# A change to a kernel

A Trainium2 kernel in raw Bass for eight cores. Each change is traced through the code before it is run; then its result is given, and at the end why.

## The inputs

From the reference program:

~~~python
D_MODEL = 1024
BATCH = 8
SEQ = 2048
DEPTH = 1
CHUNK = 64
D_RNN = D_MODEL // 2
RNN_BLOCKS = 8
RNN_BLOCK_W = D_RNN // RNN_BLOCKS
RNN_CONV_W = 4
RG_C = 8.0
ATT_HEAD_DIM = 64
D_ATT = D_MODEL // 2
N_ATT_HEADS = D_ATT // ATT_HEAD_DIM
LOOKBACK = 8
BAND = (LOOKBACK + 1) * CHUNK
REL_CLIP = 128
D_MIX = D_RNN + D_ATT
D_IN = 2 * D_RNN + 3 * D_ATT
D_FF = 2816
FFN_CONV_W = 3
EPS = 1e-6
ADA_SCALE = 0.5
NEG_INF = -1e30
kernel_name = "hybrid_rglru_chunkattn_convffn_adaln"
def setup_inputs(seed: int = 0) -> dict:
    key = jax.random.key(seed)
    ks = jax.random.split(key, 24)
    f32 = jnp.float32
    nrm = lambda k, shape, s: jax.random.normal(k, shape, f32) * s
    u = jax.random.uniform(ks[12], (DEPTH, D_RNN), f32, 0.9, 0.999)
    return {
        "x": nrm(ks[0], (BATCH, SEQ, D_MODEL), 1.0),
        "c": nrm(ks[1], (BATCH, D_MODEL), 1.0),
        "ada_w": nrm(ks[2], (DEPTH, D_MODEL, 6 * D_MODEL), ADA_SCALE * D_MODEL ** -0.5),
        "ada_b": nrm(ks[3], (DEPTH, 6 * D_MODEL), 0.02),
        "norm1_g": 1.0 + nrm(ks[4], (DEPTH, D_MODEL), 0.02),
        "w_in": nrm(ks[5], (DEPTH, D_MODEL, D_IN), D_MODEL ** -0.5),
        "rnn_conv_w": nrm(ks[6], (DEPTH, RNN_CONV_W, D_RNN), RNN_CONV_W ** -0.5),
        "rnn_conv_b": nrm(ks[7], (DEPTH, D_RNN), 0.02),
        "rg_wa": nrm(ks[8], (DEPTH, RNN_BLOCKS, RNN_BLOCK_W, RNN_BLOCK_W), RNN_BLOCK_W ** -0.5),
        "rg_ba": nrm(ks[9], (DEPTH, D_RNN), 0.02),
        "rg_wx": nrm(ks[10], (DEPTH, RNN_BLOCKS, RNN_BLOCK_W, RNN_BLOCK_W), RNN_BLOCK_W ** -0.5),
        "rg_bx": nrm(ks[11], (DEPTH, D_RNN), 0.02),
        "rg_lambda": jnp.log(u) - jnp.log1p(-u),
        "rel_bias": nrm(ks[13], (DEPTH, N_ATT_HEADS, 2 * REL_CLIP + 1), 0.5),
        "w_out": nrm(ks[14], (DEPTH, D_MIX, D_MODEL), D_MIX ** -0.5),
        "norm2_g": 1.0 + nrm(ks[15], (DEPTH, D_MODEL), 0.02),
        "w_up": nrm(ks[16], (DEPTH, D_MODEL, 2 * D_FF), D_MODEL ** -0.5),
        "ffn_conv_w": nrm(ks[17], (DEPTH, FFN_CONV_W, 2 * D_FF), FFN_CONV_W ** -0.5),
        "ffn_conv_b": nrm(ks[18], (DEPTH, 2 * D_FF), 0.02),
        "w_down": nrm(ks[19], (DEPTH, D_FF, D_MODEL), D_FF ** -0.5),
        "final_g": 1.0 + nrm(ks[20], (D_MODEL,), 0.02),
    }
~~~

## The kernel

This version passes the check below. Parts that the changes do not touch are left out, as marked.

~~~python
import contextlib
import numpy as np
import concourse.bass as bass
import concourse.mybir as mybir
from concourse.bass_utils import run_bass_kernel_spmd
F32 = mybir.dt.float32
BF16 = mybir.dt.bfloat16
ALU = mybir.AluOpType
AF = mybir.ActivationFunctionType
S = 2048
D = 1024
NCORE = 8
DFF = 2816
NFC = DFF // 128
EPS = 1e-6
NU = 4
B0 = 16512
SB_END = 229344
LAG = 3
TR = {0: (0, 1), 1: (0, 3), 2: (0, 5), 3: (0, 7), 4: (0, 7), 5: (2, 7), 6: (4, 7), 7: (6, 7)}
INP = [(p, mc, t) for p in (0, 1) for t in range(4) for mc in range(4)]
INP += [(p, mc, t) for p in (2, 3) for mc in range(4) for t in range(4)]
INP += [(4, t16, t16 // 4) for t16 in range(16)]
N_IN = len(INP)
def evicted_by_act(n):
    p = INP[n][0]
    if p == 0:
        return n % 2 == 0
    if p == 1:
        return True
    return n % 4 != 3
EV_A = list(np.cumsum([evicted_by_act(n) for n in range(N_IN)]))
EV_V = list(np.cumsum([not evicted_by_act(n) for n in range(N_IN)]))
def mixed_order():
    out, ia, ib, piece = [], 0, 0, 4
    while ia < 40 or ib < 48:
        if ia < 40 and (ib == 48 or ia * 48 <= ib * 36):
            out.append(("R", ia // 10, ia % 10))
            ia += 1
        else:
            out.append(("I", 32 + ib, 0))
            ib += 1
# ... lines 43 to 46 left out
MIX = mixed_order()
def att_steps():
    out = []
    for c in range(4):
        for qt in range(4):
            js = [4] + [j for j in (0, 1, 2, 3, 5, 6, 7) if 4 * qt - 4 + j >= 0]
            for idx, j in enumerate(js):
                tlo, thi = TR[j]
                out.append(dict(c=c, qt=qt, u=c * 4 + qt, gkb=4 * qt - 4 + j, tlo=tlo, nco=(thi - tlo + 1) * 64,
                                q0=qt * 512 + tlo * 64, d0=(tlo - 2 * j + 8) * 64, first=idx == 0, last=idx == len(js) - 1))
    return out
ATT = att_steps()
N_ATT = len(ATT)
def build_program():
    nc = bass.Bass("TRN2", target_bir_lowering=False)
    def din(name, shape):
        return nc.dram_tensor(name, list(shape), F32, kind="ExternalInput").ap()
    xT = din("xT", [D, S])
    cT = din("cT", [128, 8])
    ada_w = din("ada_w", [D, 6 * D])
    ada_bT = din("ada_bT", [128, 48])
    n1g = din("n1g", [128, 8])
    n2g = din("n2g", [128, 8])
    nfg = din("nfg", [128, 8])
    w_in = din("w_in", [D, 2560])
    cw = din("cw", [128, 16])
# ... lines 73 to 85 left out
    x2d = nc.dram_tensor("x2d", [D, S], F32, kind="Internal").ap()
    outT = nc.dram_tensor("outT", [D, S], F32, kind="ExternalOutput").ap()
    ada_v = ada_w.rearrange("(kc p) n -> p kc n", p=128)
    win_v = w_in.rearrange("(kc p) n -> p kc n", p=128)
    wout_v = w_out.rearrange("(kc p) n -> p kc n", p=128)
    off = [B0]
    def alloc(name, shape, dt, at=None):
        nbytes = int(np.prod(shape[1:])) * (4 if dt == F32 else 2)
        if at is None:
            at = off[0]
            off[0] += (nbytes + 31) // 32 * 32
            assert off[0] <= SB_END, (name, off[0])
        return nc.alloc_sbuf_tensor_at(name, list(shape), dt, offset=at)
    prm = alloc("prm", [128, 576], F32)
    pc = [0]
    def pslot(n):
        pc[0] += n
        assert pc[0] <= 576
        return prm[:, pc[0] - n:pc[0]]
    p_c, p_adab, p_mod = pslot(8), pslot(48), pslot(48)
    p_n1g, p_n2g, p_nfg = pslot(8), pslot(8), pslot(8)
    p_gm1, p_gm2 = pslot(8), pslot(8)
    p_cw, p_cb, p_ba, p_bx, p_lam, p_cl = pslot(16), pslot(4), pslot(4), pslot(4), pslot(4), pslot(4)
    p_tmp, p_fcw, p_fcb = pslot(8), pslot(132), pslot(44)
    sh1, sc1, g1m = p_mod[:, 0:8], p_mod[:, 8:16], p_mod[:, 16:24]
    sh2, sc2, g2m = p_mod[:, 24:32], p_mod[:, 32:40], p_mod[:, 40:48]
    ones_bf = alloc("ones_bf", [128, 128], BF16)
    LOW0 = off[0]
    c_bf = alloc("c_bf", [128, 8], BF16)
    ident_bf = alloc("ident_bf", [128, 128], BF16)
    wabd = alloc("wabd", [128, 512], BF16)
    wxbd = alloc("wxbd", [128, 512], BF16)
    Etab = alloc("Etab", [128, 8, 640], BF16)
    STAGE0 = off[0]
    xfull = alloc("xfull", [128, 8, 2048], F32)
    xrp = alloc("xrp", [128, 4, 2056], BF16, at=STAGE0)
    gg = alloc("gg", [128, 4, 2048], BF16, at=STAGE0 + 16448)
    qs = alloc("qs", [128, 4, 2048], BF16, at=STAGE0 + 16448 + 16384)
    ks = alloc("ks", [128, 4, 2048], BF16, at=STAGE0 + 16448 + 32768)
    off[0] = STAGE0 + 16448 + 49152
    hy = alloc("hy", [128, 8, 2048], BF16)
    vt = alloc("vt", [128, 16, 512], BF16)
    TMP0 = off[0]
    t_acc = alloc("t_acc", [128, 1024], F32)
    t_xcb = [alloc("t_xcb%d" % i, [128, 1024], BF16) for i in range(2)]
    t_A = [alloc("t_A%d" % i, [128, 1024], F32) for i in range(2)]
    t_B = [alloc("t_B%d" % i, [128, 1024], F32) for i in range(2)]
    t_C = [alloc("t_C%d" % i, [128, 1024], F32) for i in range(2)]
    rstd = alloc("rstd", [128, 2048], F32, at=TMP0)
    sqb = [alloc("sqb%d" % i, [128, 2048], BF16, at=TMP0 + 8192 + 4096 * i) for i in range(2)]
    wring = [alloc("wring%d" % i, [128, 8, 512], BF16) for i in range(3)]
    pbuf = [alloc("pbuf%d" % i, [128, 2, 512], BF16) for i in range(4)]
    rden = alloc("rden", [128, 512], F32, at=TMP0)
    aring = [alloc("aring%d" % i, [128, 8, 512], BF16) for i in range(2)]
    h2 = alloc("h2", [128, 8, 2048], BF16, at=STAGE0 + 32832)
    x2t = [alloc("x2t%d" % i, [128, 8, 512], F32, at=STAGE0 + 98368 + 16384 * i) for i in range(3)]
    sq2 = [alloc("sq2_%d" % i, [128, 512], BF16, at=STAGE0 + 65600 + 1024 * i) for i in range(2)]
    rstd2 = [alloc("rstd2_%d" % i, [128, 512], F32, at=STAGE0 + 65600 + 2048 + 2048 * i) for i in range(2)]
    ntmp = [alloc("ntmp%d" % i, [128, 512], F32, at=STAGE0 + 65600 + 6144 + 2048 * i) for i in range(4)]
    uring = [alloc("uring%d" % i, [128, 8, 256], BF16, at=LOW0 + 4096 * i) for i in range(NU)]
    gbuf = alloc("gbuf", [128, NFC, 2048], BF16, at=STAGE0 + 65600)
    CA0 = STAGE0 + 65600 + 90112
    ca0 = [[alloc("ca0_%d%d" % (i, k), [128, 1024], F32, at=CA0 + 4096 * (2 * i + k)) for k in range(2)] for i in range(2)]
    ca1 = [alloc("ca1_%d" % k, [128, 1024], F32, at=CA0 + 4096 * (4 + k)) for k in range(2)]
    WD1 = LOW0 + 4096 * NU
    WD2 = CA0 + 24576
    assert WD2 == STAGE0 + 180288 and WD2 + 3 * 5632 <= SB_END and WD1 + 5 * 5632 <= STAGE0 + 32832
    wdt = [alloc("wdt%d" % m, [128, NFC, 128], BF16, at=WD2 + 5632 * m if m < 3 else WD1 + 5632 * (m - 3)) for m in range(8)]
    x2f = [alloc("x2f%d" % i, [128, 8, 512], F32, at=STAGE0 + 32832 + 16384 * i) for i in range(2)]
    sq3 = [alloc("sq3_%d" % i, [128, 512], BF16, at=LOW0 + 1024 * i) for i in range(2)]
    rstd3 = [alloc("rstd3_%d" % i, [128, 512], F32, at=LOW0 + 2048 + 2048 * i) for i in range(2)]
    psum = nc.alloc_psum_tensor("psum", [128, 4096], F32)
    psv = psum.rearrange("p (b n) -> p b n", n=512)
    def bank(i, n=512, c0=0):
        return psum[:, i * 512 + c0:i * 512 + c0 + n]
    def banks2(i):
        return psum[:, i * 512:i * 512 + 1024]
    stack = contextlib.ExitStack()
    def sem(name):
        return stack.enter_context(nc.semaphore("s_" + name))
    prm_in, wg_in, tab_in = sem("prm_in"), sem("wg_in"), sem("tab_in")
    x_in = [sem("x_in%d" % i) for i in range(8)]
    w_in_s = [sem("w_in%d" % i) for i in range(3)]
    a_in = [sem("a_in%d" % i) for i in range(2)]
    x2_in = [sem("x2_in%d" % i) for i in range(3)]
    x2_st = [sem("x2_st%d" % i) for i in range(4)]
    u_in = [sem("u_in%d" % i) for i in range(NU)]
    wd_in = [sem("wd_in%d" % i) for i in range(8)]
    xf_in = [[sem("xf_in%d_%d" % (i, k)) for k in range(2)] for i in range(2)]
    out_st = [sem("out_st%d" % i) for i in range(2)]
    cst, c_rdy, gate_rdy, mod_v, gm1_r, xn = (sem(n) for n in ("cst", "c_rdy", "gate_rdy", "mod_v", "gm1_r", "xn"))
    a_pre, sq1, rs1, h1 = (sem(n) for n in ("a_pre", "sq1", "rs1", "h1"))
    n1_mm, mod_mm, in_mm, in_a, in_v = (sem(n) for n in ("n1_mm", "mod_mm", "in_mm", "in_a", "in_v"))
    cv_a, cv_v, xc, rg_mm, rg_t, rg_i, rg_a, rg_sq = (sem(n) for n in ("cv_a", "cv_v", "xc", "rg_mm", "rg_t", "rg_i", "rg_a", "rg_sq"))
    gx, rb, hs, a2, yr = (sem(n) for n in ("gx", "rb", "hs", "a2", "yr"))
    etm, qk_mm, ex, pv_mm, rd, ya = (sem(n) for n in ("etm", "qk_mm", "ex", "pv_mm", "rd", "ya"))
    gm2_r, out_mm, x2v, sq2s, n2_mm, rs2, nt, h2s = (
        sem(n) for n in ("gm2_r", "out_mm", "x2v", "sq2s", "n2_mm", "rs2", "nt", "h2s"))
    up_mm, ci, cm1, cm, si, gmul = (sem(n) for n in ("up_mm", "ci", "cm1", "cm", "si", "gmul"))
    dn_mm, dv, fsq, f_mm, rsf, fsc_v, fsc_a, fsc_p = (
        sem(n) for n in ("dn_mm", "dv", "fsq", "f_mm", "rsf", "fsc_v", "fsc_a", "fsc_p"))
    NP = [(kind, i) for kind, n in (("ada", 4), ("win", 5), ("wout", 2)) for i in range(n)]
    piece_no = {k: n for n, k in enumerate(NP)}
    piece_src = {"ada": ada_v, "win": win_v, "wout": wout_v}
    def w_slot(kind, i):
        n = piece_no[kind, i]
        return n % 3, 16 * (n // 3 + 1)
    def w_free(pe_side, n):
        kind, i = NP[n - 3]
        if kind == "ada":
            pe_side.wait_ge(mod_mm, i + 1)
        else:
            pe_side.wait_ge(in_mm, 16 * (i + 1))
    def sp_program(h):
        for dst, src in ((p_c, cT), (p_adab, ada_bT), (p_n1g, n1g), (p_cw, cw), (p_cb, cb), (p_ba, rba), (p_bx, rbx),
                         (p_lam, rlam), (p_n2g, n2g), (p_nfg, nfg), (p_fcw, fcw), (p_fcb, fcb)):
            h.dma_start(out=dst, in_=src[:, :]).then_inc(prm_in, 16)
        for kc in range(8):
            h.dma_start(out=xfull[:, kc, :], in_=xT[kc * 128:(kc + 1) * 128, :]).then_inc(x_in[kc], 16)
        h.wait_ge(pv_mm, N_ATT)
        h.wait_ge(ya, 16)
        h.wait_ge(yr, 8)
        def load_x(t):
            for m in range(8):
                h.dma_start(out=x2t[t % 3][:, m, :], in_=xT[m * 128:(m + 1) * 128, t * 512:(t + 1) * 512]).then_inc(x2_in[t % 3], 16)
        for t in range(3):
            load_x(t)
        for t in range(4):
            for m in range(8):
                h.wait_ge(x2v, 8 * t + m + 1)
                h.dma_start(out=x2d[m * 128:(m + 1) * 128, t * 512:(t + 1) * 512], in_=x2t[t % 3][:, m, :]).then_inc(x2_st[t], 16)
            if t == 0:
                h.wait_ge(nt, 8)
                h.wait_ge(x2_st[0], 128)
                load_x(3)
        def load_x2(t):
            h.wait_ge(x2_st[t], 128)
            for m in range(8):
                h.dma_start(out=x2f[t % 2][:, m, :], in_=x2d[m * 128:(m + 1) * 128, t * 512:(t + 1) * 512]).then_inc(xf_in[t % 2][m // 4], 16)
        h.wait_ge(up_mm, 8 * NFC)
        load_x2(0)
        load_x2(1)
        for t in range(4):
            for m in range(8):
                if m % 4 == 3:
                    h.wait_ge(fsc_p, 2 * t + m // 4 + 1)
                else:
                    h.wait_ge(fsc_v, 6 * t + m - m // 4 + 1)
                h.dma_start(out=outT[m * 128:(m + 1) * 128, t * 512:(t + 1) * 512], in_=x2f[t % 2][:, m, :]).then_inc(out_st[t % 2], 16)
# ... lines 235 to 239 left out
    def pool_program(h):
        issued = [0]
        def issue_pieces(upto):
            while issued[0] < min(upto, len(NP)):
                n = issued[0]
                if n >= 3:
                    w_free(h, n)
                kind, i = NP[n]
                h.dma_start(out=wring[n % 3][:], in_=piece_src[kind][:, :, i * 512:(i + 1) * 512]).then_inc(w_in_s[n % 3], 16)
                issued[0] += 1
        def issue_a(i):
            if i >= 6:
                h.wait_ge(mod_mm, i - 1)
            else:
                h.wait_ge(h1, 16)
            h.dma_start(out=aring[i % 2][:], in_=ada_v[:, :, i * 512:(i + 1) * 512]).then_inc(a_in[i % 2], 16)
# ... lines 256 to 260 left out
        issue_a(5)
        h.dma_start(out=ident_bf[:], in_=ident[:, :]).then_inc(tab_in, 16)
        h.dma_start(out=Etab[:], in_=tbias.rearrange("h p n -> p h n")).then_inc(tab_in, 16)
        for what, j, k in MIX:
            if what == "R" and k in (2, 5):
# ... lines 266 to 268 left out
                if c >= 2:
                    h.wait_ge(hs, c if hf == 0 else c - 1)
                    h.wait_ge(yr, c - 1)
                h.tensor_tensor(t_B[hf][:], t_A[hf][:], t_A[hf][:], ALU.mult).then_inc(a2, 1)
            elif what == "R" and k in (8, 9):
                hf = k - 8
                c = 2 * j + hf
# ... lines 276 to 278 left out
                g = gg[:, j, hf * 1024:(hf + 1) * 1024]
                h.tensor_tensor(g, g, t_B[hf][:], ALU.mult).then_inc(yr, 1)
            elif what == "M" and j + 2 < 12:
                issue_a(j + 2)
            elif what == "I" and j in (48, 64):
                issue_pieces(issued[0] + 1)
        h.wait_ge(pv_mm, N_ATT)
        un = [0]
        def issue_u(upto):
            while un[0] < min(upto, NFC):
                n = un[0]
                if n >= NU:
                    h.wait_ge(up_mm, 8 * (n - NU + 1))
                h.dma_start(out=uring[n % NU][:].rearrange("p k n -> p (k n)"), in_=wup[n]).then_inc(u_in[n % NU], 16)
                un[0] += 1
        def issue_d(m):
            h.dma_start(out=wdt[m][:].rearrange("p k n -> p (k n)"), in_=wdn[m]).then_inc(wd_in[m], 16)
        issue_u(NU)
        for t in range(4):
            for m in range(8):
                i = 8 * t + m
                if m == 0:
                    h.wait_ge(rs2, 2 * t + 2)
                if i >= 4:
                    h.wait_ge(h2s, i - 3)
                h.wait_ge(x2v, i + 1)
                h.tensor_tensor(ntmp[i % 4][:], x2t[t % 3][:, m, :], rstd2[t % 2][:], ALU.mult).then_inc(nt, 1)
            if t == 2:
                for m in range(3):
                    issue_d(m)
        def gate(f, half):
            k = 2 * f + half
            h.wait_ge(si, k + 1)
            h.wait_ge(cm, 4 * f + 2 + half + 1)
            if f == 0 and half == 0:
                h.wait_ge(h2s, 32)
                for t in range(4):
                    h.wait_ge(x2_st[t], 128)
            h.tensor_tensor(gbuf[:, f, half * 1024:(half + 1) * 1024], ca0[f % 2][half][:], ca1[half][:], ALU.mult).then_inc(gmul, 1)
        h.wait_ge(out_mm, 32)
        for f in range(NFC):
            gate(f, 0)
# ... lines 321 to 324 left out
        for t in range(4):
            for m in (3, 7):
                h.wait_ge(fsc_a, 2 * t + m // 4 + 1)
                h.wait_ge(rsf, 2 * t + 2)
                x = x2f[t % 2][:, m, :]
                h.tensor_tensor(x, x, rstd3[t % 2][:], ALU.mult).then_inc(fsc_p, 1)
    def pe_program(h):
        h.wait_ge(cst, 1)
        def mod_piece(i, slot, ready, landed, at):
            h.wait_ge(landed, at)
            if i >= 1:
                h.wait_ge(mod_v, i)
            for jj in range(4):
                j = i * 4 + jj
                for kc in range(8):
                    ins = h.matmul(bank(3, 1, j), slot[:, kc, jj * 128:(jj + 1) * 128], c_bf[:, kc:kc + 1], start=kc == 0, stop=kc == 7)
            ins.then_inc(mod_mm, 1)
# ... lines 342 to 372 left out
        for what, j, k in MIX:
# ... lines 374 to 397 left out
        h.wait_ge(rg_i, 8)
        h.wait_ge(tab_in, 32)
        h.wait_ge(etm, 16)
        def scores(k):
            g = ATT[k]
            c, nco, sb = g["c"], g["nco"], 4 * (k % 2)
            if k >= 2:
                h.wait_ge(ex, k - 1)
            for e in range(2):
                pr = slice(e * 64, (e + 1) * 64)
                h.matmul(bank(sb + e, nco), ks[pr, c, g["gkb"] * 128:(g["gkb"] + 1) * 128], qs[pr, c, g["q0"]:g["q0"] + nco], start=True, stop=False)
            for e in range(2):
                ins = h.matmul(bank(sb + e, nco), ident_bf[:], Etab[:, 2 * c + e, g["d0"]:g["d0"] + nco], start=False, stop=True)
            ins.then_inc(qk_mm, 1)
        def values(k):
            g = ATT[k]
            c, nco, u = g["c"], g["nco"], g["u"]
            ob, db = (2, 3) if u % 2 == 0 else (6, 7)
            h.wait_ge(ex, k + 1)
            if g["first"] and u >= 2:
                h.wait_ge(ya, u - 1)
            c0 = g["tlo"] * 64
            for e in range(2):
                pr = slice(e * 64, (e + 1) * 64)
                hh = 2 * c + e
                h.matmul(psum[pr, ob * 512 + c0:ob * 512 + c0 + nco], vt[:, g["gkb"], hh * 64:(hh + 1) * 64], pbuf[k % 4][:, e, 0:nco],
                         start=g["first"], stop=g["last"])
            for e in range(2):
                pr = slice(e * 64, (e + 1) * 64)
                ins = h.matmul(psum[pr, db * 512 + c0:db * 512 + c0 + nco], ones_bf[:, 0:64], pbuf[k % 4][:, e, 0:nco],
                               start=g["first"], stop=g["last"])
            ins.then_inc(pv_mm, 1)
        for k in range(N_ATT + LAG):
            if k < N_ATT:
                scores(k)
            if k >= LAG:
                values(k - LAG)
        h.wait_ge(ya, 16)
        h.wait_ge(yr, 8)
        def n2_sum(i):
            t, m = i // 8, i % 8
            h.wait_ge(sq2s, i + 1)
            if m == 0 and t >= 2:
                h.wait_ge(rs2, 2 * (t - 2) + 1)
            h.matmul(bank(6 + t % 2), ones_bf[:], sq2[i % 2][:], start=m == 0, stop=m == 7).then_inc(n2_mm, 1)
        for i in range(2):
            slot, at = w_slot("wout", i)
            h.wait_ge(w_in_s[slot], at)
        for t in range(4):
            for m in range(8):
                g = t * 8 + m
                slot, at = w_slot("wout", m // 4)
                mo = (m % 4) * 128
                if g >= 6:
                    h.wait_ge(x2v, g - 5)
                for kc in range(8):
                    y = gg[:, kc, t * 512:(t + 1) * 512] if kc < 4 else hy[:, kc, t * 512:(t + 1) * 512]
                    ins = h.matmul(bank(g % 6), wring[slot][:, kc, mo:mo + 128], y, start=kc == 0, stop=kc == 7)
                ins.then_inc(out_mm, 1)
                if g >= 2:
                    n2_sum(g - 2)
        def up_tile(f, part, t):
            for kc in range(8):
                ins = h.matmul(bank(4 * part + t), uring[f % NU][:, kc, part * 128:(part + 1) * 128], h2[:, kc, t * 512:(t + 1) * 512],
                               start=kc == 0, stop=kc == 7)
            ins.then_inc(up_mm, 1)
        h.wait_ge(u_in[0], 16)
        for part in range(2):
            for t in range(3):
                if part == 0 and t == 0:
                    h.wait_ge(h2s, 8)
                    h.wait_ge(x2v, 31)
                elif part == 0 and t == 1:
                    h.wait_ge(h2s, 16)
                    h.wait_ge(x2v, 32)
                elif part == 0:
                    h.wait_ge(h2s, 24)
                up_tile(0, part, t)
            if part == 0:
                n2_sum(30)
                n2_sum(31)
        h.wait_ge(h2s, 32)
        up_tile(0, 0, 3)
        up_tile(0, 1, 3)
        for f in range(1, NFC):
            h.wait_ge(u_in[f % NU], 16 * (f // NU + 1))
            for part in range(2):
                h.wait_ge(cm, 4 * (f - 1) + 2 * part + 2)
                for t in range(4):
                    up_tile(f, part, t)
        def last_sum(i):
            t, m = i // 8, i % 8
            h.wait_ge(fsq, i + 1)
            if m == 0 and t >= 2:
                h.wait_ge(rsf, 2 * (t - 2) + 1)
            h.matmul(bank(6 + t % 2), ones_bf[:], sq3[i % 2][:], start=m == 0, stop=m == 7).then_inc(f_mm, 1)
        def down_part(dg, ka, kb):
            t, m = dg // 8, dg % 8
            for kc in range(ka, kb):
                ins = h.matmul(bank(dg % 6), wdt[m][:, kc, :], gbuf[:, kc, t * 512:(t + 1) * 512], start=kc == 0, stop=kc == NFC - 1)
            if kb == NFC:
                ins.then_inc(dn_mm, 1)
# ... lines 500 to 520 left out
    def act_program(h):
        h.wait_ge(prm_in, 192)
        h.activation(p_tmp, p_c, AF.Tanh, scale=0.5).then_inc(a_pre, 1)
        h.activation(p_cl, p_lam, AF.Exp, scale=-1.0).then_inc(a_pre, 1)
        h.wait_ge(a_pre, 2)
        h.activation(p_cl, p_cl, AF.Ln, bias=1.0).then_inc(a_pre, 1)
        for kc in range(8):
            h.wait_ge(x_in[kc], 16)
            if kc >= 2:
                h.wait_ge(n1_mm, kc - 1)
            h.activation(sqb[kc % 2][:], xfull[:, kc, :], AF.Square).then_inc(sq1, 1)
        h.wait_ge(n1_mm, 8)
        h.activation(rstd[:], psum[:, 2048:4096], AF.Ln, bias=EPS, scale=1.0 / D).then_inc(rs1, 1)
        h.wait_ge(rs1, 1)
        h.activation(rstd[:], rstd[:], AF.Exp, scale=-0.5).then_inc(rs1, 1)
        for hf in range(2):
            hs_ = slice(hf * 1024, (hf + 1) * 1024)
            for kc in range(8):
                h.wait_ge(xn, 8 * hf + kc + 1)
                if hf == 0 and kc == 0:
                    h.wait_ge(mod_v, 4)
                h.activation(hy[:, kc, hs_], xfull[:, kc, hs_], AF.Identity, bias=sh1[:, kc:kc + 1]).then_inc(h1, 1)
        def in_evict(n):
            if not evicted_by_act(n):
                return
            p, mc, t = INP[n]
            h.wait_ge(in_mm, n + 1)
            if n == 0:
                h.wait_ge(h1, 16)
            cs = slice(t * 512, (t + 1) * 512)
            if p == 0:
                h.activation(xrp[:, mc, 8 + t * 512:8 + (t + 1) * 512], bank(n % 3), AF.Copy).then_inc(in_a, 1)
            elif p == 1:
                h.activation(gg[:, mc, cs], bank(n % 3), AF.Gelu_apprx_tanh).then_inc(in_a, 1)
            elif p == 2:
                h.activation(qs[:, mc, cs], bank(n % 3), AF.Copy, scale=0.125).then_inc(in_a, 1)
            elif p == 3:
                h.activation(ks[:, mc, cs], bank(n % 3), AF.Copy).then_inc(in_a, 1)
            else:
                h.activation(vt[:, mc, :], bank(n % 3), AF.Copy).then_inc(in_a, 1)
        for n in range(32):
            in_evict(n)
        for what, j, k in MIX:
            if what == "I":
                in_evict(j)
            elif what == "R" and k in (0, 3):
# ... lines 567 to 569 left out
                if c == 0:
                    h.wait_ge(in_a, int(EV_A[15]))
                    h.wait_ge(in_v, int(EV_V[15]))
                    h.wait_ge(cst, 5)
                else:
                    h.wait_ge(xc, c)
                h.activation(t_acc[:], xrp[:, j, c0:c0 + 1024], AF.Identity, bias=p_cb[:, j:j + 1],
                             scale=p_cw[:, j * 4 + 3:j * 4 + 4]).then_inc(cv_a, 1)
            elif what == "R" and k in (1, 4):
                hf = k // 4
                c = 2 * j + hf
# ... lines 581 to 585 left out
                h.wait_ge(rg_mm, 2 * c + 1)
                h.activation(t_A[hf][:], banks2(4), AF.Tanh, bias=p_ba[:, j:j + 1], scale=0.5).then_inc(rg_t, 1)
                h.wait_ge(rg_mm, 2 * c + 2)
                h.activation(t_C[hf][:], banks2(6), AF.Tanh, bias=p_bx[:, j:j + 1], scale=0.5).then_inc(rg_i, 1)
                h.wait_ge(rg_t, c + 1)
                h.activation(t_A[hf][:], t_A[hf][:], AF.Exp, bias=p_cl[:, j:j + 1], scale=p_cl[:, j:j + 1]).then_inc(rg_a, 1)
            elif what == "R" and k == 6:
                for hf in range(2):
                    h.wait_ge(a2, 2 * j + hf + 1)
                    h.activation(t_B[hf][:], t_B[hf][:], AF.Sqrt, bias=0.25, scale=-0.25).then_inc(rg_sq, 1)
        for k in range(N_ATT):
            nco, sb = ATT[k]["nco"], 4 * (k % 2)
            h.wait_ge(qk_mm, k + 1)
            if k >= 4:
                h.wait_ge(pv_mm, k - 3)
            h.activation(pbuf[k % 4][:, :, 0:nco], psv[:, sb:sb + 2, 0:nco], AF.Exp).then_inc(ex, 1)
        for t in range(4):
            for m in range(8):
                i = 8 * t + m
                h.wait_ge(x2v, i + 1)
                if i >= 2:
                    h.wait_ge(n2_mm, i - 1)
                h.activation(sq2[i % 2][:], x2t[t % 3][:, m, :], AF.Square).then_inc(sq2s, 1)
            h.wait_ge(n2_mm, 8 * t + 8)
            if t >= 2:
                h.wait_ge(nt, 8 * (t - 1))
            h.activation(rstd2[t % 2][:], bank(6 + t % 2), AF.Ln, bias=EPS, scale=1.0 / D).then_inc(rs2, 1)
            h.wait_ge(rs2, 2 * t + 1)
            h.activation(rstd2[t % 2][:], rstd2[t % 2][:], AF.Exp, scale=-0.5).then_inc(rs2, 1)
            for m in range(8):
                i = 8 * t + m
                if i == 0:
                    h.wait_ge(gm2_r, 1)
                h.wait_ge(nt, i + 1)
                h.activation(h2[:, m, t * 512:(t + 1) * 512], ntmp[i % 4][:], AF.Identity, bias=sh2[:, m:m + 1],
                             scale=p_gm2[:, m:m + 1]).then_inc(h2s, 1)
        def conv_first(f, part, half):
            cidx = part * NFC + f
            ca = ca0[f % 2][half] if part == 0 else ca1[half]
            b0 = 4 * part + 2 * half
            if f == 0:
                h.wait_ge(up_mm, (2, 7, 5, 8)[2 * part + half])
            else:
                h.wait_ge(up_mm, 8 * f + 4 * part + 2 * half + 2)
            if part == 0 and f >= 2:
                h.wait_ge(gmul, 2 * (f - 2) + half + 1)
            elif part == 1 and f >= 1:
                h.wait_ge(gmul, 2 * (f - 1) + half + 1)
            h.activation(ca[:], banks2(b0), AF.Identity, bias=p_fcb[:, cidx:cidx + 1], scale=p_fcw[:, cidx * 3 + 2:cidx * 3 + 3]).then_inc(ci, 1)
        def silu(f, half):
            h.wait_ge(cm, 4 * f + half + 1)
            h.activation(ca0[f % 2][half][:], ca0[f % 2][half][:], AF.Silu).then_inc(si, 1)
# ... lines 638 to 644 left out
        for t in range(4):
            for m in range(8):
                i = 8 * t + m
                h.wait_ge(dv, i + 1)
                if i >= 2:
                    h.wait_ge(f_mm, i - 1)
                h.activation(sq3[i % 2][:], x2f[t % 2][:, m, :], AF.Square).then_inc(fsq, 1)
            h.wait_ge(f_mm, 8 * t + 8)
            if t >= 2:
                h.wait_ge(fsc_v, 6 * (t - 1))
                h.wait_ge(fsc_p, 2 * (t - 1))
            h.activation(rstd3[t % 2][:], bank(6 + t % 2), AF.Ln, bias=EPS, scale=1.0 / D).then_inc(rsf, 1)
            h.wait_ge(rsf, 2 * t + 1)
            h.activation(rstd3[t % 2][:], rstd3[t % 2][:], AF.Exp, scale=-0.5).then_inc(rsf, 1)
            for m in (3, 7):
                x = x2f[t % 2][:, m, :]
                h.activation(x, x, AF.Copy, scale=p_nfg[:, m:m + 1]).then_inc(fsc_a, 1)
    def dve_program(h):
        h.memset(ones_bf[:], 1.0).then_inc(cst, 1)
        h.wait_ge(prm_in, 192)
        h.wait_ge(a_pre, 1)
        h.scalar_tensor_tensor(p_tmp, p_tmp, 1.0, p_c, ALU.add, ALU.mult).then_inc(c_rdy, 1)
        h.wait_ge(c_rdy, 1)
        h.tensor_scalar(c_bf[:], p_tmp, 0.5, None, ALU.mult).then_inc(c_rdy, 1)
        h.wait_ge(a_pre, 3)
        h.tensor_scalar(p_cl, p_cl, -4.0, None, ALU.mult).then_inc(gate_rdy, 1)
        h.tensor_scalar(p_ba, p_ba, 0.5, None, ALU.mult).then_inc(gate_rdy, 1)
        h.tensor_scalar(p_bx, p_bx, 0.5, None, ALU.mult).then_inc(gate_rdy, 1)
        def mod_add(i):
            h.wait_ge(mod_mm, i + 1)
            h.tensor_tensor(p_mod[:, i * 4:(i + 1) * 4], bank(3, 4, i * 4), p_adab[:, i * 4:(i + 1) * 4], ALU.add).then_inc(mod_v, 1)
        for i in range(4):
            mod_add(i)
        h.wait_ge(mod_v, 4)
        h.scalar_tensor_tensor(p_gm1, sc1, 1.0, p_n1g, ALU.add, ALU.mult).then_inc(gm1_r, 1)
        h.wait_ge(gm1_r, 1)
        h.wait_ge(rs1, 2)
        for hf in range(2):
            hs_ = slice(hf * 1024, (hf + 1) * 1024)
            for kc in range(8):
                h.scalar_tensor_tensor(xfull[:, kc, hs_], xfull[:, kc, hs_], p_gm1[:, kc:kc + 1], rstd[:, hs_], ALU.mult, ALU.mult).then_inc(xn, 1)
        h.wait_ge(h1, 16)
        for j in range(4):
            h.memset(xrp[:, j, 0:8], 0.0).then_inc(cst, 1)
        def in_evict(n):
            if evicted_by_act(n):
                return
            p, mc, t = INP[n]
            h.wait_ge(in_mm, n + 1)
            cs = slice(t * 512, (t + 1) * 512)
            if p == 0:
                h.tensor_copy(xrp[:, mc, 8 + t * 512:8 + (t + 1) * 512], bank(n % 3)).then_inc(in_v, 1)
            elif p == 2:
                h.tensor_scalar(qs[:, mc, cs], bank(n % 3), 0.125, None, ALU.mult).then_inc(in_v, 1)
            elif p == 3:
                h.tensor_copy(ks[:, mc, cs], bank(n % 3)).then_inc(in_v, 1)
            else:
                h.tensor_copy(vt[:, mc, :], bank(n % 3)).then_inc(in_v, 1)
        for n in range(32):
            in_evict(n)
        for what, j, k in MIX:
            if what == "I":
                in_evict(j)
            elif what == "M":
                mod_add(j)
            elif k in (0, 3):
                hf = k // 3
                c = 2 * j + hf
                if c == 0:
                    h.wait_ge(in_a, int(EV_A[15]))
                    h.wait_ge(in_v, int(EV_V[15]))
                    h.wait_ge(cst, 5)
                h.wait_ge(cv_a, c + 1)
                if c >= 2:
                    h.wait_ge(rg_mm, 2 * c - 2)
                for kk in range(3):
# ... lines 721 to 723 left out
                    if kk < 2:
                        if kk == 1:
                            h.wait_ge(cv_v, 2 * c + 1)
                        h.scalar_tensor_tensor(t_acc[:], src, wk, t_acc[:], ALU.mult, ALU.add).then_inc(cv_v, 1)
                    else:
                        h.wait_ge(cv_v, 2 * c + 2)
                        h.scalar_tensor_tensor(t_xcb[hf][:], src, wk, t_acc[:], ALU.mult, ALU.add).then_inc(xc, 1)
            elif k in (2, 5):
                hf = k // 5
                c = 2 * j + hf
                h.wait_ge(rg_i, c + 1)
                h.wait_ge(xc, c + 1)
                h.scalar_tensor_tensor(t_C[hf][:], t_C[hf][:], 1.0, t_xcb[hf][:], ALU.add, ALU.mult).then_inc(gx, 1)
            elif k in (7, 8):
                hf = k - 7
                c = 2 * j + hf
                h.wait_ge(rg_sq, c + 1)
                h.wait_ge(gx, c + 1)
                h.tensor_tensor(t_C[hf][:], t_C[hf][:], t_B[hf][:], ALU.mult).then_inc(rb, 1)
                h.wait_ge(rb, c + 1)
                h.wait_ge(rg_a, c + 1)
                h.wait_ge(a2, c + 1)
                if hf == 1:
                    h.wait_ge(hs, c)
                init = 0.0 if hf == 0 else t_B[0][:, 1023:1024]
                h.tensor_tensor_scan(t_B[hf][:], t_A[hf][:], t_C[hf][:], init, ALU.mult, ALU.add).then_inc(hs, 1)
        h.wait_ge(tab_in, 32)
        for hh in range(8):
            h.memset(Etab[0:64, hh, 576:640], -30000.0).then_inc(etm, 1)
            h.memset(Etab[64:128, hh, 0:64], -30000.0).then_inc(etm, 1)
        for k in range(N_ATT):
            g = ATT[k]
            if g["last"]:
                u, c, qt = g["u"], g["c"], g["qt"]
                ob, db = (2, 3) if u % 2 == 0 else (6, 7)
                h.wait_ge(pv_mm, k + 1)
                if u >= 1:
                    h.wait_ge(ya, u)
                h.reciprocal(rden[:], bank(db)).then_inc(rd, 1)
                h.wait_ge(rd, u + 1)
                h.tensor_tensor(hy[:, 4 + c, qt * 512:(qt + 1) * 512], bank(ob), rden[:], ALU.mult).then_inc(ya, 1)
        h.wait_ge(mod_v, 12)
        h.scalar_tensor_tensor(p_gm2, sc2, 1.0, p_n2g, ALU.add, ALU.mult).then_inc(gm2_r, 1)
        for t in range(4):
            for m in range(8):
                g = t * 8 + m
                x = x2t[t % 3][:, m, :]
                h.wait_ge(out_mm, g + 1)
                if m == 0:
                    h.wait_ge(x2_in[t % 3], 128 * (t // 3 + 1))
                h.scalar_tensor_tensor(x, bank(g % 6), g1m[:, m:m + 1], x, ALU.mult, ALU.add).then_inc(x2v, 1)
        def conv(f, part, half):
            cidx = part * NFC + f
            n = 4 * f + 2 * part + half
            ca = ca0[f % 2][half] if part == 0 else ca1[half]
            w0 = p_fcw[:, cidx * 3 + 0:cidx * 3 + 1]
            w1 = p_fcw[:, cidx * 3 + 1:cidx * 3 + 2]
            b = 2048 * part + 1024 * half
            a1, a0 = (1, 2) if half == 0 else (0, 0)
            h.wait_ge(ci, n + 1)
            h.scalar_tensor_tensor(ca[:, a1:1024], psum[:, b + a1 - 1:b + 1023], w1, ca[:, a1:1024], ALU.mult, ALU.add).then_inc(cm1, 1)
            h.wait_ge(cm1, n + 1)
            h.scalar_tensor_tensor(ca[:, a0:1024], psum[:, b + a0 - 2:b + 1022], w0, ca[:, a0:1024], ALU.mult, ALU.add).then_inc(cm, 1)
        for f in range(NFC):
            for part in range(2):
                for half in range(2):
                    conv(f, part, half)
        def last_scale(t):
            h.wait_ge(rsf, 2 * t + 2)
            h.wait_ge(dv, 8 * t + 8)
            for m in range(8):
                if m % 4 != 3:
                    x = x2f[t % 2][:, m, :]
                    h.scalar_tensor_tensor(x, x, p_nfg[:, m:m + 1], rstd3[t % 2][:], ALU.mult, ALU.mult).then_inc(fsc_v, 1)
        for t in range(4):
            for m in range(8):
# ... lines 800 to 802 left out
                if m % 4 == 0:
                    h.wait_ge(xf_in[t % 2][m // 4], 64 * (t // 2 + 1))
                h.scalar_tensor_tensor(x, bank(dg % 6), g2m[:, m:m + 1], x, ALU.mult, ALU.add).then_inc(dv, 1)
                if t >= 1 and m == 3:
                    last_scale(t - 1)
# ... lines 808 to 816 left out
def _fm(v):
    v = np.asarray(v, np.float32)
    return np.ascontiguousarray(v.reshape(-1, 128).T)
def prep_inputs(b, x, c, ada_w, ada_b, norm1_g, w_in, rnn_conv_w, rnn_conv_b, rg_wa, rg_ba, rg_wx, rg_bx,
                rg_lambda, rel_bias, w_out, norm2_g, w_up, ffn_conv_w, ffn_conv_b, w_down, final_g, shared):
    m = dict(shared)
    m["xT"] = np.ascontiguousarray(np.asarray(x[b], np.float32).T)
    m["cT"] = _fm(c[b])
    return m
# ... lines 826 to 838 left out
    def bd(w):
        w = np.asarray(w, f)
        o = np.zeros((128, 4, 128), f)
        for j in range(4):
            o[0:64, j, 0:64] = w[2 * j]
            o[64:128, j, 64:128] = w[2 * j + 1]
        return np.ascontiguousarray(o.reshape(128, 512))
# ... lines 846 to 864 left out
_NC_CACHE = {}
# ... lines 866 to 882 left out
~~~

## The check

Each version is built for the chip and then run in the instruction-level simulator with its race detector on. The run must end, and the outputs must be finite and agree with the reference within bounds. A version can fail by a data race, a semaphore race, a deadlock, NaN or inf, wrong values, a read of memory that it has not written, or a refusal by the build. The simulator fills memory that was never written with NaN and refuses most reads of bytes that still belong to an earlier tile.

## Change 1, to the kernel above

~~~diff
--- before.py
+++ after.py
@@ -57,6 +57,7 @@
     return out
 ATT = att_steps()
 N_ATT = len(ATT)
+XB = (1, 2, 0, 1)
 def build_program():
     nc = bass.Bass("TRN2", target_bir_lowering=False)
     def din(name, shape):
@@ -135,13 +136,14 @@
     sqb = [alloc("sqb%d" % i, [128, 2048], BF16, at=TMP0 + 8192 + 4096 * i) for i in range(2)]
     wring = [alloc("wring%d" % i, [128, 8, 512], BF16) for i in range(3)]
     pbuf = [alloc("pbuf%d" % i, [128, 2, 512], BF16) for i in range(4)]
-    rden = alloc("rden", [128, 512], F32, at=TMP0)
+    RD0 = off[0]
+    rden = alloc("rden", [128, 512], F32, at=RD0)
     aring = [alloc("aring%d" % i, [128, 8, 512], BF16) for i in range(2)]
     h2 = alloc("h2", [128, 8, 2048], BF16, at=STAGE0 + 32832)
     x2t = [alloc("x2t%d" % i, [128, 8, 512], F32, at=STAGE0 + 98368 + 16384 * i) for i in range(3)]
-    sq2 = [alloc("sq2_%d" % i, [128, 512], BF16, at=STAGE0 + 65600 + 1024 * i) for i in range(2)]
-    rstd2 = [alloc("rstd2_%d" % i, [128, 512], F32, at=STAGE0 + 65600 + 2048 + 2048 * i) for i in range(2)]
-    ntmp = [alloc("ntmp%d" % i, [128, 512], F32, at=STAGE0 + 65600 + 6144 + 2048 * i) for i in range(4)]
+    sq2 = [alloc("sq2_%d" % i, [128, 512], BF16, at=STAGE0 + 65600 + 1024 * i) for i in range(4)]
+    rstd2 = [alloc("rstd2_%d" % i, [128, 512], F32, at=STAGE0 + 65600 + 4096 + 2048 * i) for i in range(2)]
+    ntmp = [alloc("ntmp%d" % i, [128, 512], F32, at=STAGE0 + 65600 + 8192 + 2048 * i) for i in range(4)]
     uring = [alloc("uring%d" % i, [128, 8, 256], BF16, at=LOW0 + 4096 * i) for i in range(NU)]
     gbuf = alloc("gbuf", [128, NFC, 2048], BF16, at=STAGE0 + 65600)
     CA0 = STAGE0 + 65600 + 90112
@@ -179,8 +181,8 @@
     cv_a, cv_v, xc, rg_mm, rg_t, rg_i, rg_a, rg_sq = (sem(n) for n in ("cv_a", "cv_v", "xc", "rg_mm", "rg_t", "rg_i", "rg_a", "rg_sq"))
     gx, rb, hs, a2, yr = (sem(n) for n in ("gx", "rb", "hs", "a2", "yr"))
     etm, qk_mm, ex, pv_mm, rd, ya = (sem(n) for n in ("etm", "qk_mm", "ex", "pv_mm", "rd", "ya"))
-    gm2_r, out_mm, x2v, sq2s, n2_mm, rs2, nt, h2s = (
-        sem(n) for n in ("gm2_r", "out_mm", "x2v", "sq2s", "n2_mm", "rs2", "nt", "h2s"))
+    gm2_r, out_mm, x2v, sq2s, n2_mm, rs2, nt, ntv, h2s = (
+        sem(n) for n in ("gm2_r", "out_mm", "x2v", "sq2s", "n2_mm", "rs2", "nt", "ntv", "h2s"))
     up_mm, ci, cm1, cm, si, gmul = (sem(n) for n in ("up_mm", "ci", "cm1", "cm", "si", "gmul"))
     dn_mm, dv, fsq, f_mm, rsf, fsc_v, fsc_a, fsc_p = (
         sem(n) for n in ("dn_mm", "dv", "fsq", "f_mm", "rsf", "fsc_v", "fsc_a", "fsc_p"))
@@ -202,18 +204,18 @@
             h.dma_start(out=dst, in_=src[:, :]).then_inc(prm_in, 16)
         for kc in range(8):
             h.dma_start(out=xfull[:, kc, :], in_=xT[kc * 128:(kc + 1) * 128, :]).then_inc(x_in[kc], 16)
-        h.wait_ge(pv_mm, N_ATT)
-        h.wait_ge(ya, 16)
         h.wait_ge(yr, 8)
         def load_x(t):
             for m in range(8):
-                h.dma_start(out=x2t[t % 3][:, m, :], in_=xT[m * 128:(m + 1) * 128, t * 512:(t + 1) * 512]).then_inc(x2_in[t % 3], 16)
-        for t in range(3):
-            load_x(t)
+                h.dma_start(out=x2t[XB[t]][:, m, :], in_=xT[m * 128:(m + 1) * 128, t * 512:(t + 1) * 512]).then_inc(x2_in[XB[t]], 16)
+        load_x(0)
+        load_x(1)
+        h.wait_ge(pv_mm, N_ATT)
+        load_x(2)
         for t in range(4):
             for m in range(8):
                 h.wait_ge(x2v, 8 * t + m + 1)
-                h.dma_start(out=x2d[m * 128:(m + 1) * 128, t * 512:(t + 1) * 512], in_=x2t[t % 3][:, m, :]).then_inc(x2_st[t], 16)
+                h.dma_start(out=x2d[m * 128:(m + 1) * 128, t * 512:(t + 1) * 512], in_=x2t[XB[t]][:, m, :]).then_inc(x2_st[t], 16)
             if t == 0:
                 h.wait_ge(nt, 8)
                 h.wait_ge(x2_st[0], 128)
@@ -297,12 +299,14 @@
         for t in range(4):
             for m in range(8):
                 i = 8 * t + m
+                if t == 3 and m % 2 == 1:
+                    continue
                 if m == 0:
                     h.wait_ge(rs2, 2 * t + 2)
                 if i >= 4:
                     h.wait_ge(h2s, i - 3)
                 h.wait_ge(x2v, i + 1)
-                h.tensor_tensor(ntmp[i % 4][:], x2t[t % 3][:, m, :], rstd2[t % 2][:], ALU.mult).then_inc(nt, 1)
+                h.tensor_tensor(ntmp[i % 4][:], x2t[XB[t]][:, m, :], rstd2[t % 2][:], ALU.mult).then_inc(nt, 1)
             if t == 2:
                 for m in range(3):
                     issue_d(m)
@@ -439,7 +443,7 @@
             h.wait_ge(sq2s, i + 1)
             if m == 0 and t >= 2:
                 h.wait_ge(rs2, 2 * (t - 2) + 1)
-            h.matmul(bank(6 + t % 2), ones_bf[:], sq2[i % 2][:], start=m == 0, stop=m == 7).then_inc(n2_mm, 1)
+            h.matmul(bank(6 + t % 2), ones_bf[:], sq2[i % 4][:], start=m == 0, stop=m == 7).then_inc(n2_mm, 1)
         for i in range(2):
             slot, at = w_slot("wout", i)
             h.wait_ge(w_in_s[slot], at)
@@ -454,8 +458,8 @@
                     y = gg[:, kc, t * 512:(t + 1) * 512] if kc < 4 else hy[:, kc, t * 512:(t + 1) * 512]
                     ins = h.matmul(bank(g % 6), wring[slot][:, kc, mo:mo + 128], y, start=kc == 0, stop=kc == 7)
                 ins.then_inc(out_mm, 1)
-                if g >= 2:
-                    n2_sum(g - 2)
+                if g >= 3:
+                    n2_sum(g - 3)
         def up_tile(f, part, t):
             for kc in range(8):
                 ins = h.matmul(bank(4 * part + t), uring[f % NU][:, kc, part * 128:(part + 1) * 128], h2[:, kc, t * 512:(t + 1) * 512],
@@ -473,9 +477,9 @@
                 elif part == 0:
                     h.wait_ge(h2s, 24)
                 up_tile(0, part, t)
-            if part == 0:
-                n2_sum(30)
-                n2_sum(31)
+                if part == 0 and t == 0:
+                    for i in range(29, 32):
+                        n2_sum(i)
         h.wait_ge(h2s, 32)
         up_tile(0, 0, 3)
         up_tile(0, 1, 3)
@@ -599,26 +603,42 @@
             if k >= 4:
                 h.wait_ge(pv_mm, k - 3)
             h.activation(pbuf[k % 4][:, :, 0:nco], psv[:, sb:sb + 2, 0:nco], AF.Exp).then_inc(ex, 1)
-        for t in range(4):
-            for m in range(8):
-                i = 8 * t + m
-                h.wait_ge(x2v, i + 1)
-                if i >= 2:
-                    h.wait_ge(n2_mm, i - 1)
-                h.activation(sq2[i % 2][:], x2t[t % 3][:, m, :], AF.Square).then_inc(sq2s, 1)
+        def square2(i):
+            t, m = i // 8, i % 8
+            h.wait_ge(x2v, i + 1)
+            if i >= 4:
+                h.wait_ge(n2_mm, i - 3)
+            h.activation(sq2[i % 4][:], x2t[XB[t]][:, m, :], AF.Square).then_inc(sq2s, 1)
+        def root2(t):
             h.wait_ge(n2_mm, 8 * t + 8)
             if t >= 2:
                 h.wait_ge(nt, 8 * (t - 1))
             h.activation(rstd2[t % 2][:], bank(6 + t % 2), AF.Ln, bias=EPS, scale=1.0 / D).then_inc(rs2, 1)
             h.wait_ge(rs2, 2 * t + 1)
             h.activation(rstd2[t % 2][:], rstd2[t % 2][:], AF.Exp, scale=-0.5).then_inc(rs2, 1)
-            for m in range(8):
-                i = 8 * t + m
-                if i == 0:
-                    h.wait_ge(gm2_r, 1)
+        def shift2(i):
+            t, m = i // 8, i % 8
+            if i == 0:
+                h.wait_ge(gm2_r, 1)
+            if i < 24:
                 h.wait_ge(nt, i + 1)
-                h.activation(h2[:, m, t * 512:(t + 1) * 512], ntmp[i % 4][:], AF.Identity, bias=sh2[:, m:m + 1],
-                             scale=p_gm2[:, m:m + 1]).then_inc(h2s, 1)
+            elif m % 2 == 0:
+                h.wait_ge(nt, 24 + m // 2 + 1)
+            else:
+                h.wait_ge(ntv, m // 2 + 1)
+            h.activation(h2[:, m, t * 512:(t + 1) * 512], ntmp[i % 4][:], AF.Identity, bias=sh2[:, m:m + 1],
+                         scale=p_gm2[:, m:m + 1]).then_inc(h2s, 1)
+        for i in range(32):
+            square2(i)
+            if i >= 11:
+                if i % 8 == 3:
+                    root2(i // 8 - 1)
+                shift2(i - 11)
+        for i in range(21, 24):
+            shift2(i)
+        root2(3)
+        for i in range(24, 32):
+            shift2(i)
         def conv_first(f, part, half):
             cidx = part * NFC + f
             ca = ca0[f % 2][half] if part == 0 else ca1[half]
@@ -703,6 +723,11 @@
         for n in range(32):
             in_evict(n)
         for what, j, k in MIX:
+            if what == "R" and j == 3 and k == 0:
+                h.wait_ge(tab_in, 32)
+                for hh in range(8):
+                    h.memset(Etab[0:64, hh, 576:640], -30000.0).then_inc(etm, 1)
+                    h.memset(Etab[64:128, hh, 0:64], -30000.0).then_inc(etm, 1)
             if what == "I":
                 in_evict(j)
             elif what == "M":
@@ -747,10 +772,6 @@
                     h.wait_ge(hs, c)
                 init = 0.0 if hf == 0 else t_B[0][:, 1023:1024]
                 h.tensor_tensor_scan(t_B[hf][:], t_A[hf][:], t_C[hf][:], init, ALU.mult, ALU.add).then_inc(hs, 1)
-        h.wait_ge(tab_in, 32)
-        for hh in range(8):
-            h.memset(Etab[0:64, hh, 576:640], -30000.0).then_inc(etm, 1)
-            h.memset(Etab[64:128, hh, 0:64], -30000.0).then_inc(etm, 1)
         for k in range(N_ATT):
             g = ATT[k]
             if g["last"]:
@@ -767,11 +788,16 @@
         for t in range(4):
             for m in range(8):
                 g = t * 8 + m
-                x = x2t[t % 3][:, m, :]
+                x = x2t[XB[t]][:, m, :]
                 h.wait_ge(out_mm, g + 1)
                 if m == 0:
-                    h.wait_ge(x2_in[t % 3], 128 * (t // 3 + 1))
+                    h.wait_ge(x2_in[XB[t]], 128 * (t // 3 + 1))
                 h.scalar_tensor_tensor(x, bank(g % 6), g1m[:, m:m + 1], x, ALU.mult, ALU.add).then_inc(x2v, 1)
+        h.wait_ge(rs2, 8)
+        h.wait_ge(x2v, 32)
+        for m in (1, 3, 5, 7):
+            h.wait_ge(h2s, 24 + m - 3)
+            h.tensor_tensor(ntmp[m % 4][:], x2t[XB[3]][:, m, :], rstd2[1][:], ALU.mult).then_inc(ntv, 1)
         def conv(f, part, half):
             cidx = part * NFC + f
             n = 4 * f + 2 * part + half
~~~

### Trace

1. The hunks in order.
- `XB = (1, 2, 0, 1)` maps out-projection tile t to an x2t buffer.
- `rden` moves from `TMP0` to `RD0`. `sq2` grows to four slots, and `rstd2` and `ntmp` shift up.
- A new semaphore `ntv` joins the list, making nine names for nine targets.
- SP loads x tiles 0 and 1 after `yr` alone, and tile 2 after `pv_mm`. Its `ya` wait is gone.
- Pool skips odd m of tile 3 in the `nt` loop.
- PE uses `sq2[i % 4]`, runs sums three groups late, and places the last three after `up_tile(0, 0, 0)`.
- ACT interleaves squares, roots and shifts.
- DVE moves the Etab memsets into MIX and multiplies odd m of tile 3, counted by `ntv`.

2. Bytes, relative to STAGE0. hy is 65600..98368, vt is 98368..114752, and TMP0 is 114752. The t_ buffers take 32768, to 147520. wring runs to 172096 and pbuf to 180288, which is RD0. An `at=` allocation does not advance `off`, so `aring0` also begins at RD0. aring still ends at 196672, absolute 228320, against SB_END 229344. Space is unchanged.

3. Does `rden` race with aring0? Aring0's last printed piece is 10 (`issue_a(j + 2)`, below 12). PE reads it before its `mod_mm` increment. `mod_add(11)` runs in DVE's MIX and waits `mod_mm` 12, before any reciprocal on that queue. The wdt[0] DMA also lands on RD0. Pool issues it after its tile 2 waits on `x2v` up to 24; `x2v` stems from DVE after PE's `wait_ge(ya, 16)`. Both sides are ordered.

4. Early loads. Tile 0 goes to x2t1, 114752..131136: t_acc, t_xcb and t_A. Tile 1 goes to x2t2, 131136..147520: t_B and t_C. Attention runs meanwhile, using vt, pbuf, qs, ks, gg, hy, Etab and the moved rden; none lies there. Is `yr` 8 enough without `ya` and `pv_mm`? The eighth gate reads t_B[1] written by the eighth scan. Its wait is in lines 276 to 278, left out; a gate needs that scan's result. The scan waits `rb`, `rg_a`, `a2`; `gx` required `rg_i` 8, hence `rg_mm` 16, so PE has read t_xcb. t_acc's readers precede on DVE, whose queue is strict FIFO as the Trainium skill states under PSUM. Subject to that unseen wait, every user is finished.

5. Tile 2 goes to x2t0, exactly vt's bytes. `h.wait_ge(pv_mm, N_ATT)` stands before `load_x(2)`, so PE's reads of vt are complete. hy is not touched by any load, so dropping `ya` exposes nothing.

6. x2_in counts: buffer 1 gets 128 then 256, and buffers 2 and 0 get 128 each. DVE waits `128 * (t // 3 + 1)`: 128, 128, 128, 256, matching. Tile 3 reuses buffer 1 after `nt` 8 and `x2_st[0]` 128. `nt` 8 follows `rs2` 2, which follows `n2_mm` 8 and so squares 0 to 7. All readers of tile 0 are done, and DVE's first wait on that semaphore lies before the later increments.

7. Scratch: sq2 65600..69696, rstd2 ..73792, ntmp ..81984. hy chunk 4 begins at 65600 + 16384 = 81984. Out-projection reads hy only for kc at least 4, so the fit is exact. The dead chunks 0 to 3 were last read by the input projection.

8. ACT and PE rings. square2(4) waits `n2_mm` 1, and `n2_sum(0)` follows group 3. square2(11) waits `n2_mm` 8; `n2_sum(7)` follows group 10. root2(0) at i=11 needs the same 8. root2(1) at i=19 needs 16, from group 18; root2(2) at i=27 needs 24, from group 26. square2(31) waits 28, from `n2_sum(27)` at group 30. Slot i%4 matches the wait i-3 for a one-based count.

9. Could the interleaving deadlock around load 3? That load needs `nt` 8; Pool's i=7 needs `h2s` 4, given by shift2(3) at i=14, needing `x2v` 15. DVE first stalls for load 3 at g=24, and PE does not need `x2v` 25 before group 30. No cycle forms.

10. Norm banks. `n2_sum(16)` overwrites bank 6 after `rs2` 1, when root2(0)'s Ln has read it. `n2_sum(24)` waits `rs2` 3 for bank 7. Out-projection groups use banks 0 to 5.

11. Tail of PE. `up_tile(0,0,0)` writes bank 0 after `x2v` 31, the release of group 30. Sums 29 to 31 then go to bank 7 and need `sq2s` 32. ACT reaches square2(31) with shifts up to 19 and no need of later PE work. Tile t=1 waits `x2v` 32. t=2 waits `h2s` 24, and ACT issues shift2(21..23) before root2(3). Bank 6 for part 1, t=2 is free, because `h2s` 24 follows root2(2). Bank 7 comes after `h2s` 32. The up_mm order is unchanged, so (2, 7, 5, 8) still fits.

12. Split of tile 3. Pool runs m = 0, 2, 4, 6, so nt ends at 28; shift2 waits 25, 26, 27, 28. DVE m = 1, 3, 5, 7 uses slots 1, 3, 1, 3 and waits `h2s` 22, 24, 26, 28. The former holders are i = 21, 23, 25, 27, whose shifts give exactly those counts. ntv waits are 1 to 4. Pool's i=24 waits `h2s` 21 and i=26 waits 23, for holders 20 and 22.

13. Can DVE and ACT wait on each other there? DVE's `rs2` 8 comes from root2(3), after shift 23. Shift 25 waits ntv 1, which needs only `h2s` 22. m=5 needs `h2s` 26, which is shift 25. The chain advances alternately. DVE reads its own x2t writes after `x2v` 32, and rstd2[1] after `rs2` 8. Operands are full-partition SBUF tiles starting at partition 0.

14. Reuse of rstd2[1] at root2(3) waits `nt` 16, so tile 1's Pool reads are done. gbuf's first gate waits `h2s` 32, which follows ntv 4 and nt 28, so it cannot overwrite live ntmp, rstd2 or x2t. `x2_st` covers the stores.

15. Etab memsets. Both table DMAs are issued by Pool before its MIX, and DVE waits `tab_in` 32 before the j=3, k=0 step, which occurs once. The 16 `etm` increments remain, and PE waits `etm` 16 before scores. Nothing Pool does before those DMAs is seen to need this DVE step.

16. No fault was found. The riskiest access is the x tile load over t_acc to t_C during attention; `h.wait_ge(yr, 8)` closes it through the scan chain, with rden moved off those bytes. Left-out lines in act_program, dve_program and pool_program hold some waits. The forecast is a pass.

Verdict before the run: it passes the check (chance of passing: 90 in 100).

### Result

The version passed the check. It also gave the right result on a Trainium2 chip.

## Why change 1 passed

A near version failed with a data race:

~~~text
RaceCondition: Single-core race (core 0)
WRITE(sq2_0_83) without proper synchronization with prior op READ(sq2_0_83) which is PE instruction #2035, but this WRITE is only synchronized with PE instructions through #2025.
Prior Instruction I-3306 :  PE Matmult out=[dt.float32@psum_set+3072:[[4096, 128], [1, 512]]] in=[dt.bfloat16@sq2_0_83_set:[[512, 128], [1, 512]], dt.bfloat16@ones_bf_44_set:[[128, 128], [1, 128]]] start_tensor_calc=False stop_tensor_calc=False tile_size=(128, 128) tile_position=(0, 0)  update:S[s_n2_mm]++1
[cut]
~~~

From that version to this one:

~~~diff
--- before.py
+++ after.py
@@ -444,5 +444,5 @@
             if m == 0 and t >= 2:
                 h.wait_ge(rs2, 2 * (t - 2) + 1)
-            h.matmul(bank(6 + t % 2), ones_bf[:], sq2[i % 2][:], start=m == 0, stop=m == 7).then_inc(n2_mm, 1)
+            h.matmul(bank(6 + t % 2), ones_bf[:], sq2[i % 4][:], start=m == 0, stop=m == 7).then_inc(n2_mm, 1)
         for i in range(2):
             slot, at = w_slot("wout", i)
~~~

The likeliest place to break was the widened `sq2` ring. ACT now writes `sq2[i % 4]` and, from i = 4, waits besides `x2v` i + 1 only for `n2_mm` i - 3, while PE's sums run three groups late. That wait proves n2_sum(i-4) finished and no later sum. It suffices because PE reads `sq2[i % 4]`, so the slot's previous reader is exactly n2_sum(i-4).

The near version kept PE on `sq2[i % 2]`. There, slot 0 is also read by n2_sum(2), but square2(4) waits only for `n2_mm` 1 and `x2v` 5.

The message names the write of `sq2_0` and a PE read into `psum_set+3072` (bank 6) that neither starts nor stops its group. That fits n2_sum(2). The gap from #2025 to #2035 also fits: from the last matmul of group 4 there are n2_sum(1), eight matmuls of group 5, then n2_sum(2), ten in all. The exact pair is likely; n2_sum(6) against square2(8) has the same shape. PE would also have summed the wrong squares; that was not run to a value.

The deciding rule comes from the code: reader and writer must use one ring depth, and the writer's wait must prove at least the slot's previous reader finished.

The trace in hindsight. Step 8 decided it: slot `i % 4` matched with the wait i - 3. Step 9 is false in "PE does not need `x2v` 25 before group 30": only the direct wait comes there. n2_sum(24), after group 27, waits `sq2s` 25, and square2(24) waits `x2v` 25. No cycle follows, since load 3 needs only `nt` 8 and `x2_st[0]` 128, both far earlier. Step 4 rested on left-out lines for the gate's wait and PE's use of t_xcb; it named the first as unseen, and step 16 named the left-out lines of act_program, dve_program and pool_program but not those of pe_program. Step 4 is also wrong to list gg among the buffers that attention uses: no printed attention line touches it. Nothing follows from that, since gg lies below the loaded bytes. The pass settles the early loads for the simulator, and the chip run gave the right result.

To carry over. When a ring is deepened and its consumer runs later, check that the writer's index and the reader's index both use the new depth, and that the writer's release wait proves the slot's previous reader finished.
